# A change to a kernel

A Trainium2 kernel in raw Bass. Each change is traced through the code before it is run; then its result is given, and at the end why.

## The inputs

From the reference program:

~~~python
D_MODEL = 1024
BATCH = 1
SEQ = 512
DEPTH = 1
CHUNK = 64
N_META = 16
LEAD_PAD = 112
QBLOCK = 128
MIX_WIDTH = D_MODEL
RET_HEADS = 4
RET_DIM = MIX_WIDTH // 2 // RET_HEADS
DSA_HEADS = 8
DSA_OUT_DIM = MIX_WIDTH // 2 // DSA_HEADS
DSA_KV_DIM = 128
DSA_QK_DIM = DSA_KV_DIM
IDX_HEADS = 8
IDX_DIM = 64
DSA_TOPK_MAX = 256
ROPE_THETA = 10000.0
PEER_HEADS = 8
PEER_NKEYS = 128
PEER_N_EXPERTS = PEER_NKEYS * PEER_NKEYS
PEER_KEY_DIM = 256
PEER_TOPK = 16
PEER_BLOCK = 128
EPS = 1e-6
NEG = -1e30
SPLIT_SIZES = (RET_HEADS * RET_DIM,) * 4 + (DSA_HEADS * DSA_QK_DIM, DSA_KV_DIM, DSA_KV_DIM,
                                            IDX_HEADS * IDX_DIM, IDX_DIM, IDX_HEADS)
IN_WIDTH = sum(SPLIT_SIZES)
kernel_name = "hybrid_retention_dsa_peer_meta"
_drawn_inputs = setup_inputs
def setup_inputs(seed: int = 0) -> dict:
    key = jax.random.key(seed)
    ks = jax.random.split(key, 12)
    f32 = jnp.float32
    x = jax.random.normal(ks[0], (BATCH, SEQ, D_MODEL), f32)
    meta_tokens = jax.random.normal(ks[1], (N_META, D_MODEL), f32)
    norm_mix = 1.0 + 0.02 * jax.random.normal(ks[2], (DEPTH, D_MODEL), f32)
    w_in = jax.random.normal(ks[3], (DEPTH, D_MODEL, IN_WIDTH), f32) * D_MODEL ** -0.5
    w_uv = jax.random.normal(ks[4], (DEPTH, DSA_HEADS, DSA_KV_DIM, DSA_OUT_DIM), f32) * DSA_KV_DIM ** -0.5
    w_out = jax.random.normal(ks[5], (DEPTH, MIX_WIDTH, D_MODEL), f32) * MIX_WIDTH ** -0.5
    norm_ffn = 1.0 + 0.02 * jax.random.normal(ks[6], (DEPTH, D_MODEL), f32)
    peer_wq = jax.random.normal(ks[7], (DEPTH, D_MODEL, PEER_HEADS, PEER_KEY_DIM), f32) * D_MODEL ** -0.5
    peer_subkeys = jax.random.normal(ks[8], (DEPTH, PEER_HEADS, 2, PEER_NKEYS, PEER_KEY_DIM // 2), f32) * (PEER_KEY_DIM // 2) ** -0.5
    peer_u = jax.random.normal(ks[9], (DEPTH, PEER_N_EXPERTS, D_MODEL), f32) * D_MODEL ** -0.5
    peer_v = jax.random.normal(ks[10], (DEPTH, PEER_N_EXPERTS, D_MODEL), f32) * PEER_HEADS ** -0.5
    norm_final = 1.0 + 0.02 * jax.random.normal(ks[11], (D_MODEL,), f32)
    return {"x": x, "meta_tokens": meta_tokens, "norm_mix": norm_mix, "w_in": w_in,
            "w_uv": w_uv, "w_out": w_out, "norm_ffn": norm_ffn, "peer_wq": peer_wq,
            "peer_subkeys": peer_subkeys, "peer_u": peer_u, "peer_v": peer_v,
            "norm_final": norm_final}
def setup_inputs(seed=0):
    import zlib
    import numpy as np
    out = dict(_drawn_inputs(seed))
    spreads = {}
    factors = {}
    for name, (base, spread) in spreads.items():
        noise = np.random.default_rng([zlib.crc32(name.encode()), seed]).standard_normal(out[name].shape)
        drawn = base * np.exp(spread * noise) if base else spread * noise
        out[name] = __import__('jax').numpy.asarray(drawn.astype(out[name].dtype))
    for name, factor in factors.items():
        out[name] = (out[name] * factor).astype(out[name].dtype)
    return out
~~~

## The kernel

This version passes the check below. Parts that the changes do not touch are left out, as marked.

~~~python
from contextlib import ExitStack
import numpy as np
import concourse.bass as bass
from concourse import mybir
P = 128
D = 1024
KT = D // P
META = 16
FRAMES = 512
NB = FRAMES // P
ROWS = META + FRAMES
CHUNK = 64
# ... lines 13 to 16 left out
PEER_HEADS, NKEYS, PEER_TOPK = 8, 128, 16
# ... lines 18 to 25 left out
U32 = mybir.dt.uint32
ALU = mybir.AluOpType
ACT = mybir.ActivationFunctionType
AX = mybir.AxisListType
# ... lines 30 to 42 left out
MISC_W = 256 + IDX_DIM + IDX_HEADS
FIRST_SPLIT = 4
ROUND_COST = 150
# ... lines 46 to 58 stand in the diff
    out = {}
    for name, d in (("rope128", RET_DIM), ("rope64", IDX_DIM)):
        inv = (f(10000.0) ** (-np.arange(0, d // 2, dtype=f) * f(2.0) / f(d))).astype(f)
# ... lines 62 to 80 left out
    out["iota"] = np.tile(np.arange(P, dtype=f), (P, 1))
    return out
def program(nc, io):
    with ExitStack() as ctx:
        in_phase, lasting = [], []
        def sem(name):
            in_phase.append(nc.alloc_semaphore(name))
            return in_phase[-1]
        def lasting_sem(name):
            lasting.append(nc.alloc_semaphore(name))
            return lasting[-1]
# ... lines 92 to 95 left out
        def sb(name, shape, dt=F32, c=None, side=None):
            return (c or ctx).enter_context(nc.sbuf_tensor(name, shape, dt, side=side))
        def sb_high(name, shape, dt=F32, c=None):
            return sb(name, shape, dt, c, "right")
        ident = sb("ident", [P, P])
        iota = sb("iota", [P, P])
        psum = ctx.enter_context(nc.psum_tensor("psum", [P, 8, 512], F32))
# ... lines 103 to 111 stand in the diff
            with ExitStack() as c:
                st = dict(
                    rq_t=sb("rq_t", [P, RET_HEADS, FRAMES], c=c),
                    rk_t=sb("rk_t", [P, RET_HEADS, ROWS], c=c),
                    rv=sb("rv", [P, NB + 1, 512], c=c),
                    gate=sb("gate", [P, NB, 512], c=c),
# ... lines 118 to 122 left out
                with ExitStack() as c2:
                    hi = sb("h_hi", [P, KT, ROWS], F32R, c=c2)
                    lo = sb("h_lo", [P, KT, ROWS], F32R, c=c2)
                    ws = WeightStream(c2, "in", lasting_sem, sb)
# ... lines 127 to 133 left out
            h2 = mixed
            with ExitStack() as c:
                high = ExitStack()
# ... lines 137 to 163 stand in the diff
def normed_inputs(c, hi, lo, mixed, st, ws, **base):
    spare = st["gate"][0:META].rearrange("p b n -> p (b n)")
    norm_rows(c, mixed, (spare[:, 0:D], spare[:, D:2 * D]), base["io"]["norm_mix"], hi, lo, None, "mix", ws=ws,
              **base)
def norm_rows(c, xs, meta, g_dram, hi, lo, sums, name, nc, io, sem, sb, psum, ident, iota, ws=None, **_):
# ... lines 169 to 173 left out
    ss = sums if sums is not None else sb("ss_" + name, [P, nblk], c=c)
# ... lines 175 to 183 left out
    turned = sem("turned_" + name)
# ... lines 185 to 191 left out
    with nc.Block() as block:
        @block.sync
        def _(sp):
            if meta:
                sp.dma_start(ident[:], io["ident"]).then_inc(ident_in, 16)
                for b in range(NB):
                    sp.dma_start(xs[:, b], io["x"][b * P:(b + 1) * P, :]).then_inc(rows_in[b], 16)
                sp.dma_start(xm, io["meta_tokens"]).then_inc(rows_in[NB], 16)
# ... lines 200 to 203 left out
            if meta:
                sp.dma_start(iota[:], io["iota"]).then_inc(iota_in, 16)
# ... lines 206 to 212 left out
        def _(dve):
            if meta:
                nc.vector.memset(ss[:], 1.0).then_inc(ss_init, 1)
# ... lines 216 to 282 left out
class WeightStream:
    def __init__(self, c, name, sem, sb, ring=WRING):
        self.ring = ring
        self.raw = sb("raw_" + name, [P, RAWRING, 512], c=c)
        self.hi = sb("whi_" + name, [P, ring, 512], F32R, c=c)
        self.lo = sb("wlo_" + name, [P, ring, 512], F32R, c=c)
        self.loaded = [sem(f"w_loaded_{name}{i}") for i in range(RAWRING)]
        self.hi_done = sem("w_hi_" + name)
        self.lo_done = sem("w_lo_" + name)
        self.used = sem("w_used_" + name)
def load_unit(sp, ws, u, pieces):
    if u >= RAWRING:
        sp.wait_ge(ws.lo_done, u - RAWRING + 1)
    at = 0
    for src in pieces:
# ... lines 298 to 327 left out
def project(c, hi, lo, st, mixed, ws, nc, io, sem, sb, psum, ident, **_):
# ... lines 329 to 350 left out
    copied = sem("plain_copied")
    outs = []
    for ci, (name, _, meta) in enumerate(CHUNKS):
# ... lines 354 to 361 left out
    order = list(range(NB))[::-1]
# ... lines 363 to 374 left out
    rounds_at, done, at = [[] for _ in outs], 0, first_round
# ... lines 376 to 381 left out
    def rows(b):
        return META if b == NB else P
# ... lines 384 to 395 left out
    with nc.Block() as block:
# ... lines 397 to 455 left out
        def dve_rotate(dve, i):
            n = nrot[i]
            _, name, b = outs[i]
            r, bank = rows(b), psum[:, i % 4, :]
# ... lines 460 to 546 left out
        def _(act):
            def copy_turned(i):
# ... lines 549 to 551 left out
                bank = psum[:, 4 + n % 2, :]
# ... lines 553 to 565 left out
            def copy_plain(i):
                _, name, b = outs[i]
                wait_output(act, i)
                r, bank = rows(b), psum[:, i % 4, :]
# ... lines 570 to 617 left out
def mixing(c, st, mixed, nc, io, sem, sb, psum, ident, **_):
# ... lines 619 to 640 left out
    def keys(j):
# ... lines 642 to 672 left out
    with nc.Block() as block:
# ... lines 674 to 680 left out
        def _(pe):
# ... lines 682 to 689 left out
            def weigh(h):
                pe.wait_ge(decayed, (h + 1) * (NB + 1))
                for b in range(NB):
                    for j in range(b + 2):
                        m, at = (META if j == 0 else P), b * P - queries(j)
# ... lines 695 to 752 left out
        def _(dve):
# ... lines 754 to 771 left out
            def normalize(h):
                cols = slice(h * P, (h + 1) * P)
# ... lines 774 to 777 left out
                nc.vector.tensor_tensor(mixed[:, :, cols], mixed[:, :, cols], st["gate"][:, :, cols],
                                        ALU.mult)
# ... lines 780 to 850 left out
def output_projection(c, mixed, h2, m_hi, m_lo, ss, wq, ut, nc, io, sem, sb, psum, ident, **_):
# ... lines 852 to 854 left out
    turned = sem("m_turned")
# ... lines 856 to 862 left out
    with nc.Block() as block:
# ... lines 864 to 878 left out
        def _(pe):
# ... lines 880 to 885 left out
            for half in range(2):
                for b in range(NB):
                    n = half * NB + b
                    bank = 4 + n if n < 4 else n - 4
                    for k in range(KT):
# ... lines 891 to 897 left out
                        cols = slice(b * P, (b + 1) * P)
# ... lines 899 to 918 left out
        def _(dve):
# ... lines 920 to 927 left out
            for n in range(2 * NB):
                half, b = divmod(n, NB)
                dve.wait_ge(projected, n + 1)
                bank = 4 + n if n < 4 else n - 4
                cols = slice(half * 512, half * 512 + 512)
                nc.vector.tensor_tensor(h2[:, b, cols], psum[:, bank, :], x[:, b, cols], ALU.add).then_inc(added, 1)
class TileStream:
    def __init__(self, c, name, sem, sb, psum, banks):
        self.raw = sb("ts_raw_" + name, [P, 2, KT, P], c=c)
        self.hi = sb("ts_hi_" + name, [P, 2, KT, P], F32R, c=c)
        self.lo = sb("ts_lo_" + name, [P, 2, KT, P], F32R, c=c)
        self.bank = [psum[:, b, :] for b in banks]
        self.loaded = [sem(f"ts_loaded_{name}{i}") for i in range(2)]
        self.hi_done = sem("ts_hi_" + name)
        self.lo_done = sem("ts_lo_" + name)
        self.product_done = sem("ts_product_" + name)
        self.bank_read = sem("ts_bank_read_" + name)
    def load(self, sp, tiles, n, slot, e, first):
        if not first:
            sp.wait_ge(self.lo_done, n - 1)
        sp.dma_start(self.raw[:, slot], tiles[bass.ds(e, 1)].rearrange("o p k m -> p (o k) m")) \
            .then_inc(self.loaded[slot], 16)
    def split_hi(self, nc, act, n, slot, use, first):
        act.wait_ge(self.loaded[slot], use * 16)
        if not first:
            act.wait_ge(self.product_done, n - 1)
        nc.scalar.activation(self.hi[:, slot], self.raw[:, slot], ACT.Copy).then_inc(self.hi_done, 1)
    def split_lo(self, eng_ops, eng, n, slot):
        eng.wait_ge(self.hi_done, n + 1)
        eng_ops.tensor_tensor(self.lo[:, slot], self.raw[:, slot], self.hi[:, slot].bitcast(F32),
                              ALU.subtract).then_inc(self.lo_done, 1)
    def product(self, nc, pe, x_hi, x_lo, n, slot, first):
        pe.wait_ge(self.lo_done, n + 1)
        if not first:
            pe.wait_ge(self.bank_read, n - 1)
        for k in range(KT):
            last = three_pass(nc, self.bank[slot], self.hi[:, slot, k], self.lo[:, slot, k], x_hi[:, k], x_lo[:, k],
                              k == 0, k == KT - 1)
        last.then_inc(self.product_done, 1)
class UpTiles(TileStream):
    def __init__(self, c, name, sem, sb, psum, banks):
        super().__init__(c, name, sem, sb, psum, banks)
        self.out = sb("ut_out_" + name, [P, 2, FRAMES], c=c)
        self.stored = [sem(f"ut_stored_{name}{i}") for i in range(2)]
        self.sparse_stored = [sem(f"ut_sparse_stored_{name}{i}") for i in range(2)]
    def gelu(self, nc, act, n, slot):
        act.wait_ge(self.product_done, n + 1)
        if n >= 2:
            act.wait_ge(self.stored[slot], 16 * min(n // 2, (NKEYS - RESIDENT) // 2))
            act.wait_ge(self.sparse_stored[slot], 16 * (n // 2))
        nc.scalar.activation(self.out[:, slot], self.bank[slot], ACT.Gelu).then_inc(self.bank_read, 1)
    def store(self, sp, acts_d, acts_s, n, slot):
        sp.wait_ge(self.bank_read, n + 1)
# ... lines 981 to 987 stand in the diff
    STEPS = NG * NB
    K = PEER_TOPK
    sub_keys = sb("sub_keys", [P, SETS, NKEYS], c=c)
# ... lines 991 to 998 left out
    place = sb("place", [P, NB, PEER_HEADS, K], U32, c=c)
    place_half = sb("place_half", [P, 2, PEER_HEADS, K], U32, c=c)
    place_f = sb("place_f", [P, 2, PEER_HEADS, K], c=c)
# ... lines 1002 to 1012 stand in the diff
    step = sem("route_step")
    s_read = sem("s_read")
    cand_done = sem("cand_done")
    cand_read = sem("cand_read")
    centered = sem("centered")
    exped = sem("exped")
# ... lines 1019 to 1026 stand in the diff
    queries, ups, j, t = [], [], G, 0
    for n in range(STEPS):
        q = min(SETS - j, (1, 1, 2, 0)[n % NB])
# ... lines 1030 to 1034 left out
    with nc.Block() as block:
        @block.sync
        def _(sp):
            def load_q(j):
                wq.load(sp, io["peer_wq"], j, j % 2, j, j < 2)
# ... lines 1040 to 1046 stand in the diff
                for j in queries[n]:
                    if j + 2 < SETS:
# ... lines 1049 to 1054 stand in the diff
        def _(pe):
            def query(j):
                wq.product(nc, pe, x_hi, x_lo, j, j % 2, j < 2)
            def scores(n):
# ... lines 1059 to 1061 left out
                if b == 0:
                    pe.wait_ge(wq.bank_read, (g + 1) * G)
# ... lines 1064 to 1079 left out
                    query(j)
                for t in ups[n]:
                    up(t)
# ... lines 1083 to 1096 stand in the diff
                wq.split_hi(nc, act, j, j % 2, j // 2 + 1, j < 2)
            def copy_q(j):
                g, x = divmod(j, G)
                act.wait_ge(wq.product_done, j + 1)
                if g >= 2:
                    act.wait_ge(s_done, (g - 1) * NB)
                nc.scalar.activation(q_t[:, g % 2 * G + x], wq.bank[j % 2], ACT.Copy).then_inc(wq.bank_read, 1)
            def copy_scores(n):
# ... lines 1105 to 1107 left out
                nc.scalar.activation(s[:, n % 2].rearrange("p g m -> p (g m)"), psum[:, 2 + n % 4, :],
                                     ACT.Copy).then_inc(s_copied, 1)
            def split_u(t):
                ut.split_hi(nc, act, t, t % 2, t // 2 + 1, t < 2)
            def finish_up(t):
                ut.gelu(nc, act, t, t % 2)
                split_u(t + 2)
# ... lines 1115 to 1132 left out
            act.wait_ge(centered, NB)
            for b in range(NB):
                nc.scalar.activation(gates[:, b], gates[:, b], ACT.Exp).then_inc(exped, 1)
# ... lines 1136 to 1149 stand in the diff
                steps[0] += 1
                last.then_inc(step, 1)
                dve.wait_ge(step, steps[0])
# ... lines 1153 to 1174 left out
            def hits(b):
# ... lines 1176 to 1179 left out
                for t in range(2):
                    nc.vector.tensor_tensor(
                        hit[:, b % 2, t].rearrange("p h k j -> p (h k) j"),
# ... lines 1183 to 1205 stand in the diff
                top16(G, lambda x: s[:, n % 2, x], lambda x: work[:, x], lambda x: top_v[:, b, g * G + x],
                      lambda x: top_i[:, b, g * G + x], s_read)
                if n:
                    rank_candidates(n - 1)
            dve.wait_ge(ut.lo_done, sel_up)
# ... lines 1211 to 1213 left out
            dve.wait_ge(cand_read, STEPS)
            for b in range(NB):
                nc.vector.tensor_tensor(gates[:, b], best[:, b], best[:, b, :, 0:1].broadcast_to([P, PEER_HEADS, K]),
                                        ALU.subtract).then_inc(centered, 1)
# ... lines 1218 to 1226 left out
            settle(last)
            for b in range(1, NB):
                hits(b)
# ... lines 1230 to 1245 stand in the diff
                ut.split_lo(nc.gpsimd, pool, t, t % 2)
            for n in range(STEPS):
                g, b = divmod(n, NB)
# ... lines 1249 to 1263 left out
            for b in range(NB):
                for t in range(2):
                    pool.wait_ge(hit_done, 2 * b + t + 1)
# ... lines 1267 to 1336 stand in the diff
    c_hi_done = sem("c_hi_done")
    c_lo_done = sem("c_lo_done")
    down_done = sem("down_done")
    bank_done = sem("down_bank_done")
    row_in = [sem(f"sparse_row_in{i}") for i in range(GATHERED)]
    picked_in = [sem(f"sparse_act_in{i}") for i in range(2)]
    weighed = sem("sparse_weighed")
# ... lines 1344 to 1347 left out
    def rows_by(e):
        return min(SLOTS, max(0, e - FIRST_ROW) * SLOTS // (NKEYS - FIRST_ROW - RING))
    def kept_at(n):
        return n - FIRST_KEPT
# ... lines 1352 to 1388 stand in the diff
                dve.wait_ge(up_gate_in[k % 2], 16 * (k // 2 + 1))
# ... lines 1390 to 1396 stand in the diff
                nc.vector.tensor_tensor(dn.coef[:, e % 2], dn.act_in[:, i], dn.gate_in[:, i], ALU.mult).then_inc(coef_done, 1)
            def low(e):
# ... lines 1399 to 1411 stand in the diff
                into = acc[:, NB - 1] if j % 2 else dn.more[:]
                dve.wait_ge(row_in[r], 16 * (j // GATHERED + 1))
                if j >= 2:
# ... lines 1415 to 1433 stand in the diff
                    keep(n)
                if n >= LEAD and (n - LEAD) % 2:
                    low((n - LEAD) // 2)
            dve.wait_ge(ut.product_done, NKEYS)
            nc.vector.memset(dn.more[:], 0.0).then_inc(more_zero, 1)
# ... lines 1439 to 1447 left out
            dve.wait_ge(row_added, SLOTS)
            nc.vector.tensor_tensor(acc[:, NB - 1], acc[:, NB - 1], dn.more[:], ALU.add).then_inc(acc_done, 1)
            for n in range(OUTS):
                b, half = divmod(n, 2)
                cols = slice(half * 512, half * 512 + 512)
                dve.wait_ge(bank_done, n + 1)
# ... lines 1454 to 1471 stand in the diff
                    b, half = divmod(n, 2)
                    cols, dcols = slice(b * P, (b + 1) * P), slice(half * 512, half * 512 + 512)
                    last = three_pass(nc, psum[:, n, :], dn.c_hi[:, i, cols], dn.c_lo[:, i, cols],
                                      dn.v_hi[:, i, dcols], dn.v_lo[:, i, dcols], first, final)
                    if final:
# ... lines 1477 to 1495 stand in the diff
                for i in range(RING):
                    down(it * RING + i, i, False, False)
            for i in range(RING):
# ... lines 1499 to 1510 stand in the diff
                ut.gelu(nc, act, R + n, n % 2)
            def next_split(n):
                if n + 2 < TILES:
# ... lines 1514 to 1539 stand in the diff
                    split_down((n - LEAD) // 2)
            for e in range(EARLY, NKEYS):
                split_down(e)
            load_root_table(nc, sb, c, "down", ident)
            for at, b in enumerate([NB - 1] + list(range(DENSE_BLOCKS))):
                act.wait_ge(acc_done, 1 + 2 * at)
                nc.scalar.activation(dn.rows[:, 0], acc[:, b], ACT.Square,
                                     accum_out=ss[:, b:b + 1]).then_inc(squared, 1)
# ... lines 1548 to 1575 stand in the diff
                if n + 2 < TILES:
                    ut.load(sp, io["peer_u"], R + n + 2, n % 2, R + n + 2, False)
# ... lines 1578 to 1613 stand in the diff
            for i in range(2):
                pool.wait_ge(ut.sparse_stored[i], 16 * (NKEYS // 2))
            for j in range(BODY):
# ... lines 1617 to 1625 left out
def final_norm(c, h, ss, g, g_in, nc, io, sem, sb, **_):
# ... lines 1627 to 1633 left out
    with nc.Block() as block:
        @block.sync
        def _(sp):
            for b in range(NB):
                sp.wait_ge(scaled, b + 1)
                sp.dma_start(io["out"][b * P:(b + 1) * P, :], y[:, b]).then_inc(stored, 16)
            sp.wait_ge(stored, 16 * NB)
        @block.scalar
        def _(act):
            act.wait_ge(mean_done, 1)
            nc.scalar.activation(rstd[:], ss[:], ACT.Sqrt).then_inc(root, 1)
        @block.vector
        def _(dve):
            nc.vector.tensor_scalar(ss[:], ss[:], 1.0 / D, EPS, ALU.mult, ALU.add).then_inc(mean_done, 1)
            dve.wait_ge(root, 1)
            newton_rstd(nc, dve, sb, sem, c, "final", rstd[:], ss[:], rstd_done)
            dve.wait_ge(g_in, 16)
            for b in range(NB):
                nc.vector.scalar_tensor_tensor(out=y[:, b], in0=h[:, b], scalar=rstd[:, b:b + 1], in1=g[:],
                                               op0=ALU.mult, op1=ALU.mult).then_inc(scaled, 1)
# ... lines 1654 to 1671 left out
def kernel(**inputs):
# ... lines 1673 to 1676 left out
    io = {k: nc.dram_tensor("in_" + k, v.shape, F32, kind="ExternalInput").ap() for k, v in arrays.items()}
    io["out"] = nc.dram_tensor("out", (FRAMES, D), F32, kind="ExternalOutput").ap()
# ... lines 1679 to 1681 left out
~~~

## The check

Each version is built for the chip and then run in the instruction-level simulator with its race detector on. The run must end, and the outputs must be finite and agree with the reference within bounds. A version can fail by a data race, a semaphore race, a deadlock, NaN or inf, wrong values, a read of memory that it has not written, or a refusal by the build. The simulator fills memory that was never written with NaN and refuses most reads of bytes that still belong to an earlier tile.

## Change 1, to the kernel above

~~~diff
--- before.py
+++ after.py
@@ -46,13 +46,12 @@
 WRING = 16
 RAWRING = 4
 ROUTE_TILES = 24
-RESIDENT = 32
+RESIDENT = 16
 DENSE_BLOCKS = NB - 1
 DENSE = DENSE_BLOCKS * P
 SLOTS = PEER_HEADS * PEER_TOPK
-HALF_CHUNK = 64
-PIECES = 8
-GATE_STORES = DENSE // HALF_CHUNK * PIECES
+ZERO_COLS = 1536
+ZERO_STORES = P * DENSE // ZERO_COLS
 def tables():
     f = np.float32
     pos = np.concatenate([np.arange(META, ROWS), np.arange(META)]).astype(f)
@@ -103,9 +102,7 @@
         gates_d = nc.dram_tensor("gate_map", (NKEYS, P, DENSE), F32, kind="Internal").ap()
         acts_d = nc.dram_tensor("up_acts", (NKEYS - RESIDENT, P, DENSE), F32, kind="Internal").ap()
         acts_s = nc.dram_tensor("up_acts_sparse", (NKEYS, P, P), F32, kind="Internal").ap()
-        gates_stored = [lasting_sem(f"gates_stored{i}") for i in range(2)]
-        base = dict(nc=nc, io=io, sem=sem, sb=sb, psum=psum, ident=ident, iota=iota, gates_d=gates_d, acts_d=acts_d, acts_s=acts_s,
-                    gates_stored=gates_stored)
+        base = dict(nc=nc, io=io, sem=sem, sb=sb, psum=psum, ident=ident, iota=iota, gates_d=gates_d, acts_d=acts_d, acts_s=acts_s)
         with ExitStack() as rows_ctx:
             mixed = sb("mixed", [P, NB, D], c=rows_ctx)
             ss_final = sb("ss_final", [P, NB], c=rows_ctx)
@@ -137,27 +134,25 @@
                 x_hi = sb_high("x_hi", [P, KT, FRAMES], F32R, c=high)
                 x_lo = sb_high("x_lo", [P, KT, FRAMES], F32R, c=high)
                 ut = UpTiles(high, "u", lasting_sem, sb_high, psum, (6, 7))
-                sparse = dict(v_row=sb("sparse_v_row", [P, SLOTS], U32, c=c), act_at=sb("sparse_act_at", [P, SLOTS], U32, c=c),
-                              gate=sb("sparse_gate", [P, SLOTS], c=c))
-                with ExitStack() as c2:
-                    picks = [sb(n, [P, DENSE], c=c2) for n in ("i1_t", "i2_t", "g_t")]
-                    with ExitStack() as c3:
-                        wq = TileStream(c3, "wq", lasting_sem, sb, psum, (0, 1))
-                        ss = sb("ss_ffn", [P, NB], c=c3)
-                        with ExitStack() as c4:
-                            output_projection(c4, mixed, h2, x_hi, x_lo, ss, wq, ut, **base)
-                        with ExitStack() as c4:
-                            norm_rows(c4, h2, None, io["norm_ffn"], x_hi, x_lo, ss, "ffn", **base)
-                        with ExitStack() as c4:
-                            route(c4, x_hi, x_lo, *picks, sparse, wq, ut, **base)
-                    with ExitStack() as c3:
-                        gm = GateTiles(c3, sb)
+                places = dict(v_row=sb("v_row", [P, SLOTS], U32, c=c), act_at=sb("act_at", [P, SLOTS], U32, c=c),
+                              gate_at=sb("gate_at", [P, DENSE_BLOCKS, SLOTS], U32, c=c))
+                gates = sb("gates", [P, NB, PEER_HEADS, PEER_TOPK], c=c)
+                zeroed = lasting_sem("gates_zeroed")
+                with ExitStack() as c3:
+                    wq = TileStream(c3, "wq", lasting_sem, sb, psum, (0, 1))
+                    ss = sb("ss_ffn", [P, NB], c=c3)
+                    with ExitStack() as c4:
+                        output_projection(c4, mixed, h2, x_hi, x_lo, ss, wq, ut, **base)
+                    with ExitStack() as c4:
+                        norm_rows(c4, h2, None, io["norm_ffn"], x_hi, x_lo, ss, "ffn", **base)
+                    with ExitStack() as c4:
+                        route(c4, x_hi, x_lo, places, gates, zeroed, wq, ut, **base)
                 high.close()
                 g_final = sb_high("g_final", [P, D], c=c)
                 g_final_in = lasting_sem("g_final_in")
                 with ExitStack() as c2:
                     dn = DownTiles(c2, sb, sb_high)
-                    experts(c2, x_hi, x_lo, h2, *picks, sparse, ut, gm, dn, ss_final, g_final, g_final_in, **base)
+                    experts(c2, x_hi, x_lo, h2, places, gates, zeroed, ut, dn, ss_final, g_final, g_final_in, **base)
                 with ExitStack() as c2:
                     final_norm(c2, h2, ss_final, g_final, g_final_in, **base)
             nc.clear_and_free_semaphores(in_phase + lasting)
@@ -981,7 +976,7 @@
         if n < NKEYS - RESIDENT:
             sp.dma_start(acts_d[n], self.out[:, slot, 0:DENSE]).then_inc(self.stored[slot], 16)
         sp.dma_start(acts_s[n], self.out[:, slot, DENSE:FRAMES]).then_inc(self.sparse_stored[slot], 16)
-def route(c, x_hi, x_lo, i1_t, i2_t, g_t, sparse, wq, ut, nc, io, sem, sb, psum, ident, iota, acts_d, acts_s, **_):
+def route(c, x_hi, x_lo, places, gates, zeroed, wq, ut, nc, io, sem, sb, psum, ident, iota, gates_d, acts_d, acts_s, **_):
     G = 4
     SETS = 2 * PEER_HEADS
     NG = SETS // G
@@ -1002,11 +997,12 @@
     idx_f = sb("idx_f", [P, 2, PEER_HEADS, 2, K], c=c)
     hit = sb("hit", [P, 2, 2, PEER_HEADS, K, K], c=c)
     picked = sb("picked", [P, 2, 2, PEER_HEADS, K], c=c)
-    gates = sb("gates", [P, NB, PEER_HEADS, K], c=c)
+    zeros = sb("zeros", [P, ZERO_COLS], c=c)
     gsum = sb("gate_sum", [P, NB, PEER_HEADS], c=c)
-    act_row = sb("act_row", [P, SLOTS], c=c)
+    expert = sb("expert", [P, SLOTS], c=c)
     diag = sb("frame_diag", [P, P], c=c)
-    frame = sb("frame", [P, 1], c=c)
+    frame = sb("frame", [P, NB], c=c)
+    zeros_done = sem("zeros_done")
     keys_in = sem("keys_in")
     s_done = sem("s_done")
     s_copied = sem("s_copied")
@@ -1019,8 +1015,7 @@
     hit_done = sem("hit_done")
     mul_done = sem("mul_done")
     picked_done = sem("picked_done")
-    turned = sem("picked_turned")
-    copied = sem("picked_copied")
+    placed = sem("placed")
     steps = [0]
     SEL = 3
     sel_up = ROUTE_TILES - SEL * NB
@@ -1040,7 +1035,10 @@
             def next_up(t):
                 ut.load(sp, io["peer_u"], t + 2, t % 2, t + 2, False)
                 ut.store(sp, acts_d, acts_s, t, t % 2)
+            def store_zeros(x):
+                sp.dma_start(gates_d.rearrange("e p f -> e (p f)")[:, x * ZERO_COLS:(x + 1) * ZERO_COLS], zeros[:]).then_inc(zeroed, 16)
             sp.dma_start(sub_keys[:], io["sub_keys"]).then_inc(keys_in, 16)
+            sp.wait_ge(zeros_done, 1)
             for j in range(2, G + 2):
                 load_q(j)
             for n in range(STEPS):
@@ -1049,6 +1047,8 @@
                         load_q(j + 2)
                 for t in ups[n]:
                     next_up(t)
+                for x in range(n * ZERO_STORES // STEPS, (n + 1) * ZERO_STORES // STEPS):
+                    store_zeros(x)
             for t in range(sel_up, ROUTE_TILES):
                 next_up(t)
         @block.tensor
@@ -1083,14 +1083,6 @@
             for b in range(NB):
                 for x in range(SEL):
                     up(sel_up + SEL * b + x)
-                if b >= DENSE_BLOCKS:
-                    continue
-                pe.wait_ge(picked_done, b + 1)
-                flat = "p h k -> p (h k)"
-                bank = psum[:, 2 + b % 4]
-                nc.tensor.transpose(bank[:, 0:P], picked[:, b % 2, 0].rearrange(flat), ident[:])
-                nc.tensor.transpose(bank[:, P:2 * P], picked[:, b % 2, 1].rearrange(flat), ident[:])
-                nc.tensor.transpose(bank[:, 2 * P:3 * P], gates[:, b].rearrange(flat), ident[:]).then_inc(turned, 1)
         @block.scalar
         def _(act):
             def split_q(j):
@@ -1136,14 +1128,6 @@
             for b in range(NB):
                 for x in range(SEL):
                     finish_up(sel_up + SEL * b + x)
-                if b >= DENSE_BLOCKS:
-                    continue
-                act.wait_ge(turned, b + 1)
-                cols = slice(b * P, (b + 1) * P)
-                bank = psum[:, 2 + b % 4, :]
-                nc.scalar.activation(i1_t[:, cols], bank[:, 0:P], ACT.Copy)
-                nc.scalar.activation(i2_t[:, cols], bank[:, P:2 * P], ACT.Copy)
-                nc.scalar.activation(g_t[:, cols], bank[:, 2 * P:3 * P], ACT.Copy).then_inc(copied, 1)
         @block.vector
         def _(dve):
             def settle(last):
@@ -1183,23 +1167,28 @@
                         place_f[:, t].rearrange("p h k -> p (h k)").unsqueeze(2).broadcast_to([P, PEER_HEADS * K, K]),
                         iota[:, 0:K].unsqueeze(1).broadcast_to([P, PEER_HEADS * K, K]), ALU.is_equal).then_inc(hit_done, 1)
             def sums(b):
-                if b >= 2:
-                    dve.wait_ge(turned, b - 1)
                 for t in range(2):
                     dve.wait_ge(mul_done, 2 * b + t + 1)
                     last = nc.vector.tensor_reduce(picked[:, b % 2, t], hit[:, b % 2, t], AX.X, ALU.add)
                 last.then_inc(picked_done, 1)
                 dve.wait_ge(picked_done, b + 1)
-            def sparse_places():
-                i1, i2 = (picked[:, (NB - 1) % 2, t].rearrange("p h k -> p (h k)") for t in range(2))
-                nc.vector.tensor_copy(sparse["gate"][:], gates[:, NB - 1].rearrange("p h k -> p (h k)"))
-                nc.vector.scalar_tensor_tensor(out=sparse["v_row"][:], in0=i1, scalar=float(NKEYS), in1=i2,
-                                               op0=ALU.mult, op1=ALU.add)
-                nc.vector.scalar_tensor_tensor(out=act_row[:], in0=i2, scalar=float(P), in1=i1,
-                                               op0=ALU.mult, op1=ALU.add)
-                settle(nc.vector.tensor_tensor(diag[:], ident[:], iota[:], ALU.mult))
-                settle(nc.vector.tensor_reduce(frame[:], diag[:], AX.X, ALU.add))
-                nc.vector.tensor_scalar(sparse["act_at"][:], act_row[:], float(P), frame[:, 0:1], ALU.mult, ALU.add)
+            def addresses(b):
+                i1, i2 = (picked[:, b % 2, t].rearrange("p h k -> p (h k)") for t in range(2))
+                if b >= DENSE_BLOCKS:
+                    nc.vector.scalar_tensor_tensor(out=places["v_row"][:], in0=i1, scalar=float(NKEYS), in1=i2,
+                                                   op0=ALU.mult, op1=ALU.add)
+                nc.vector.scalar_tensor_tensor(out=expert[:], in0=i2, scalar=float(P), in1=i1,
+                                               op0=ALU.mult, op1=ALU.add).then_inc(placed, 1)
+                dve.wait_ge(placed, b + 1)
+                if b < DENSE_BLOCKS:
+                    nc.vector.tensor_scalar(places["gate_at"][:, b], expert[:], float(DENSE), frame[:, b:b + 1],
+                                            ALU.mult, ALU.add)
+                else:
+                    nc.vector.tensor_scalar(places["act_at"][:], expert[:], float(P), frame[:, 0:1], ALU.mult, ALU.add)
+            settle(nc.vector.tensor_tensor(diag[:], ident[:], iota[:], ALU.mult))
+            settle(nc.vector.tensor_reduce(frame[:, 0:1], diag[:], AX.X, ALU.add))
+            for b in range(1, NB):
+                nc.vector.tensor_scalar(frame[:, b:b + 1], frame[:, 0:1], float(P * b), None, ALU.add)
             for n in range(STEPS):
                 g, b = divmod(n, NB)
                 dve.wait_ge(s_copied, n + 1)
@@ -1230,16 +1219,18 @@
                 for x in range(2, SEL + 1):
                     low_u(sel_up + SEL * (b - 1) + x)
                 sums(b - 1)
+                addresses(b - 1)
                 low_u(sel_up + SEL * b + 1)
             for x in range(2, SEL):
                 low_u(sel_up + SEL * (NB - 1) + x)
             sums(NB - 1)
             low_u(ROUTE_TILES)
-            sparse_places()
+            addresses(NB - 1)
         @block.gpsimd
         def _(pool):
             def low_q(j):
                 wq.split_lo(nc.gpsimd, pool, j, j % 2)
+            nc.gpsimd.memset(zeros[:], 0.0).then_inc(zeros_done, 1)
             for j in range(2, G + 1):
                 low_q(j)
             for t in ups[0][1:]:
@@ -1267,70 +1258,47 @@
                     nc.gpsimd.tensor_tensor(hit[:, b % 2, t], hit[:, b % 2, t],
                                             idx_f[:, b % 2, :, t].unsqueeze(2).broadcast_to([P, PEER_HEADS, K, K]),
                                             ALU.mult).then_inc(mul_done, 1)
-GATE_STEP, BANKROWS, PARTS = 16, 4, 3
-class GateTiles:
-    def __init__(self, c, sb):
-        self.stage = sb("gate_stage", [P, 2, NKEYS, HALF_CHUNK], c=c)
-        self.iota_b = sb("iota_b", [P, NKEYS], BF16, c=c)
-        self.g_b = sb("g_part_b", [P, PARTS, DENSE], BF16, c=c)
-        self.g_f = sb("g_part_f", [P, PARTS - 1, DENSE], c=c)
-        self.rest = sb("g_rest", [P, DENSE], c=c)
-        self.twice = sb("key_twice", [P, 2, DENSE, 2], BF16, c=c)
-        self.g_twice = sb("g_twice", [P, PARTS, DENSE, 2], BF16, c=c)
-        self.one1 = sb("one1", [P, 2, GATE_STEP, NKEYS], BF16, c=c)
-        self.one2 = sb("one2", [P, GATE_STEP, NKEYS], BF16, c=c)
-        self.val2 = sb("val2", [P, 2, PARTS, GATE_STEP, NKEYS], BF16, c=c)
 class DownTiles:
     RING = 4
+    RAW = 8
     GATHERED = 8
     def __init__(self, c, sb, sb_high):
         self.resident = sb("resident_coef", [P, RESIDENT, DENSE], c=c)
         self.up_gate = sb("up_gate", [P, 2, DENSE], c=c)
-        self.v_raw = sb("v_raw", [P, self.RING, D], c=c)
+        self.v_raw = sb("v_raw", [P, self.RAW, D], c=c)
         self.v_hi = sb("v_hi", [P, self.RING, D], F32R, c=c)
         self.v_lo = sb("v_lo", [P, self.RING, D], F32R, c=c)
         self.c_hi = sb("c_hi", [P, self.RING, DENSE], F32R, c=c)
         self.c_lo = sb("c_lo", [P, self.RING, DENSE], F32R, c=c)
         self.rows = sb_high("sparse_rows", [P, self.GATHERED, D], c=c)
-        self.act_in = sb_high("act_in", [P, self.RING, DENSE], c=c)
-        self.gate_in = sb_high("gate_in", [P, self.RING, DENSE], c=c)
+        self.act_in = sb_high("act_in", [P, self.RAW, DENSE], c=c)
+        self.gate_in = sb_high("gate_in", [P, self.RAW, DENSE], c=c)
         self.coef = sb_high("coef", [P, 2, DENSE], c=c)
         self.more = sb_high("sparse_more", [P, D], c=c)
         self.picked = sb_high("sparse_act", [P, SLOTS], c=c)
         self.weight = sb_high("sparse_weight", [P, SLOTS], c=c)
-def experts(c, x_hi, x_lo, acc, i1_t, i2_t, g_t, sparse, ut, gm, dn, ss, g_final, g_final_in, nc, io, sem, sb, psum, ident, iota, gates_d,
-            acts_d, acts_s, gates_stored, **_):
+def experts(c, x_hi, x_lo, acc, places, gates, zeroed, ut, dn, ss, g_final, g_final_in, nc, io, sem, sb, psum, ident, iota, gates_d,
+            acts_d, acts_s, **_):
     R = ROUTE_TILES
     TILES = NKEYS - R
     FIRST_KEPT = TILES - RESIDENT
-    STEP = GATE_STEP
-    PAIRS = NKEYS // 2
-    chunks = DENSE // HALF_CHUNK
-    STEPS = DENSE // STEP
-    inner = HALF_CHUNK // STEP
-    piece = NKEYS // PIECES
-    banks = STEP // BANKROWS
-    RING, GATHERED = dn.RING, dn.GATHERED
+    RING, RAW, GATHERED = dn.RING, dn.RAW, dn.GATHERED
     BODY = GATHERED
     FIRST_ROW = 10
     OUTS = 2 * DENSE_BLOCKS
     EARLY = RING
     LEAD = TILES - 2 * EARLY
-    assert STEPS % 2 == 0 and STEPS + PIECES < FIRST_KEPT and FIRST_KEPT < LEAD
+    assert FIRST_KEPT < LEAD
+    per_head = SLOTS // PEER_HEADS
     order = list(range(NKEYS - RESIDENT, NKEYS)) + list(range(NKEYS - RESIDENT))
     ndense = NB - DENSE_BLOCKS
     assert ndense == 1
-    g_split = sem("g_split")
-    spread = sem("twice_done")
-    one2_done = sem("one2_done")
-    hot_done = sem("one_hots_done")
-    mapped = sem("rows_mapped")
-    staged = sem("staged")
+    scattered = [sem(f"gates_scattered{b}") for b in range(DENSE_BLOCKS)]
     up_gate_in = [sem(f"up_gate_in{i}") for i in range(2)]
     kept = sem("coef_kept")
-    v_in = [sem(f"d_v_in{i}") for i in range(RING)]
-    act_in = [sem(f"d_act_in{i}") for i in range(RING)]
-    gate_in = [sem(f"d_gate_in{i}") for i in range(RING)]
+    v_in = [sem(f"d_v_in{i}") for i in range(RAW)]
+    act_in = [sem(f"d_act_in{i}") for i in range(RAW)]
+    gate_in = [sem(f"d_gate_in{i}") for i in range(RAW)]
     v_hi_done = sem("v_hi_done")
     v_lo_done = sem("v_lo_done")
     coef_done = sem("coef_done")
@@ -1352,37 +1320,6 @@
     with nc.Block() as block:
         @block.vector
         def _(dve):
-            def split_gates():
-                nc.vector.tensor_copy(gm.g_b[:, 0], g_t[:]).then_inc(g_split, 1)
-                dve.wait_ge(g_split, 1)
-                nc.vector.tensor_copy(gm.g_f[:, 0], gm.g_b[:, 0]).then_inc(g_split, 1)
-                dve.wait_ge(g_split, 2)
-                nc.vector.tensor_tensor(gm.rest[:], g_t[:], gm.g_f[:, 0], ALU.subtract).then_inc(g_split, 1)
-                dve.wait_ge(g_split, 3)
-                nc.vector.tensor_copy(gm.g_b[:, 1], gm.rest[:]).then_inc(g_split, 1)
-                dve.wait_ge(g_split, 4)
-                nc.vector.tensor_copy(gm.g_f[:, 1], gm.g_b[:, 1]).then_inc(g_split, 1)
-                dve.wait_ge(g_split, 5)
-                nc.vector.tensor_tensor(gm.g_b[:, 2], gm.rest[:], gm.g_f[:, 1], ALU.subtract).then_inc(g_split, 1)
-                dve.wait_ge(g_split, 6)
-            def one_hots(n, par):
-                tokens = slice(n * STEP, (n + 1) * STEP)
-                def pairs(tile):
-                    return tile.rearrange("p n (q t) -> p n q t", t=2)
-                def token(tile):
-                    return tile[:, tokens].unsqueeze(2).broadcast_to([P, STEP, PAIRS, 2])
-                if n:
-                    dve.wait_ge(hot_done, n)
-                keys = gm.iota_b[:].rearrange("p (q t) -> p q t", t=2).unsqueeze(1).broadcast_to([P, STEP, PAIRS, 2])
-                nc.vector.tensor_tensor(pairs(gm.one2[:]), keys, token(gm.twice[:, 1]), ALU.is_equal).then_inc(one2_done, 1)
-                if n >= 2:
-                    dve.wait_ge(mapped, (n - 1) * banks)
-                nc.vector.tensor_tensor(pairs(gm.one1[:, par]), keys, token(gm.twice[:, 0]), ALU.is_equal)
-                dve.wait_ge(one2_done, n + 1)
-                for x in range(PARTS):
-                    last = nc.vector.tensor_tensor(pairs(gm.val2[:, par, x]), pairs(gm.one2[:]), token(gm.g_twice[:, x]),
-                                                   ALU.mult)
-                last.then_inc(hot_done, 1)
             def keep(n):
                 k = kept_at(n)
                 dve.wait_ge(ut.bank_read, R + n + 1)
@@ -1390,7 +1327,7 @@
                 nc.vector.tensor_tensor(dn.resident[:, k], ut.out[:, n % 2, 0:DENSE], dn.up_gate[:, k % 2],
                                         ALU.mult).then_inc(kept, 1)
             def product(e):
-                i, use = e % RING, (e - RESIDENT) // RING + 1
+                i, use = e % RAW, (e - RESIDENT) // RAW + 1
                 dve.wait_ge(act_in[i], 16 * use)
                 dve.wait_ge(gate_in[i], 16 * use)
                 dve.wait_ge(c_lo_done, e - 1)
@@ -1399,13 +1336,14 @@
                 i = e % RING
                 raw_c = dn.resident[:, e] if e < RESIDENT else dn.coef[:, e % 2]
                 dve.wait_ge(v_hi_done, e + 1)
-                nc.vector.tensor_tensor(dn.v_lo[:, i], dn.v_raw[:, i], dn.v_hi[:, i].bitcast(F32), ALU.subtract).then_inc(v_lo_done, 1)
+                nc.vector.tensor_tensor(dn.v_lo[:, i], dn.v_raw[:, e % RAW], dn.v_hi[:, i].bitcast(F32), ALU.subtract).then_inc(v_lo_done, 1)
                 dve.wait_ge(c_hi_done, e + 1)
                 nc.vector.tensor_tensor(dn.c_lo[:, i], raw_c, dn.c_hi[:, i].bitcast(F32), ALU.subtract).then_inc(c_lo_done, 1)
             def weigh(body):
                 cols = slice(body * BODY, (body + 1) * BODY)
                 dve.wait_ge(picked_in[body % 2], 16 * BODY * (body // 2 + 1))
-                nc.vector.tensor_tensor(dn.weight[:, cols], dn.picked[:, cols], sparse["gate"][:, cols], ALU.mult).then_inc(weighed, 1)
+                nc.vector.tensor_tensor(dn.weight[:, cols], dn.picked[:, cols],
+                                        gates[:, NB - 1].rearrange("p h k -> p (h k)")[:, cols], ALU.mult).then_inc(weighed, 1)
                 dve.wait_ge(weighed, body + 1)
             def add_row(j):
                 r = j % GATHERED
@@ -1415,19 +1353,8 @@
                     dve.wait_ge(row_added, j - 1)
                 nc.vector.scalar_tensor_tensor(out=into, in0=dn.rows[:, r], scalar=dn.weight[:, j:j + 1], in1=into,
                                                op0=ALU.mult, op1=ALU.add).then_inc(row_added, 1)
-            nc.vector.tensor_copy(gm.iota_b[:], iota[:])
-            split_gates()
-            for x, src in enumerate((i1_t, i2_t)):
-                for t in range(2):
-                    nc.vector.tensor_copy(gm.twice[:, x, :, t], src[:]).then_inc(spread, 1)
-            for x in range(PARTS):
-                for t in range(2):
-                    nc.vector.tensor_copy(gm.g_twice[:, x, :, t], gm.g_b[:, x]).then_inc(spread, 1)
             ut.split_lo(nc.vector, dve, R + 1, 1)
-            dve.wait_ge(spread, 4 + 2 * PARTS)
             for n in range(TILES):
-                if n < STEPS:
-                    one_hots(n, n % 2)
                 if n + 2 < TILES:
                     ut.split_lo(nc.vector, dve, n + (R + 2), n % 2)
                 if n >= FIRST_KEPT:
@@ -1454,18 +1381,6 @@
                 nc.vector.tensor_tensor(acc[:, b, cols], psum[:, n, :], acc[:, b, cols], ALU.add).then_inc(acc_done, 1)
         @block.tensor
         def _(pe):
-            def rows(n, par, first):
-                pe.wait_ge(hot_done, n + 1)
-                for r in range(STEP):
-                    q, at = divmod(r, BANKROWS)
-                    if at == 0 and not first:
-                        pe.wait_ge(staged, n * banks - (banks - 1 - q))
-                    out = psum[:, q, at * P:(at + 1) * P]
-                    for x in range(PARTS):
-                        last = nc.tensor.matmul(out, gm.one1[:, par, r], gm.val2[:, par, x, r], start=x == 0,
-                                                stop=x == PARTS - 1)
-                    if at == BANKROWS - 1:
-                        last.then_inc(mapped, 1)
             def down(e, i, first, final):
                 pe.wait_ge(c_lo_done, e + 1)
                 for n in range(OUTS):
@@ -1477,19 +1392,9 @@
                         last.then_inc(bank_done, 1)
                 if not final:
                     last.then_inc(down_done, 1)
-            ut.product(nc, pe, x_hi, x_lo, R, 0, False)
-            for par in range(2):
-                ut.product(nc, pe, x_hi, x_lo, R + par + 1, 1 - par, False)
-                rows(par, par, par == 0)
-            with pe.Fori(1, STEPS // 2) as it:
+            with pe.Fori(0, TILES // 2) as it:
                 for par in range(2):
-                    ut.product(nc, pe, x_hi, x_lo, it * 2 + (R + par + 1), 1 - par, False)
-                    rows(it * 2 + par, par, False)
-            with pe.Fori(STEPS // 2, TILES // 2 - 1) as it:
-                for par in range(2):
-                    ut.product(nc, pe, x_hi, x_lo, it * 2 + (R + par + 1), 1 - par, False)
-            ut.product(nc, pe, x_hi, x_lo, R + TILES - 1, 1, False)
-            pe.wait_ge(staged, STEPS * banks)
+                    ut.product(nc, pe, x_hi, x_lo, it * 2 + (R + par), par, False)
             for i in range(RING):
                 down(i, i, i == 0, False)
             with pe.Fori(1, NKEYS // RING - 1) as it:
@@ -1499,12 +1404,6 @@
                 down(NKEYS - RING + i, i, False, i == RING - 1)
         @block.scalar
         def _(act):
-            def copy_rows(n, at, par):
-                for q in range(banks):
-                    act.wait_ge(mapped, n * banks + (q + 1))
-                    nc.scalar.activation(
-                        gm.stage[:, par, :, bass.ds(at + q * BANKROWS, BANKROWS)].rearrange("p i n -> p n i"),
-                        psum[:, q, :].rearrange("p (n i) -> p n i", i=NKEYS), ACT.Copy).then_inc(staged, 1)
             def finish_up(n):
                 if n >= FIRST_KEPT + 2:
                     act.wait_ge(kept, kept_at(n) - 1)
@@ -1514,26 +1413,17 @@
                     ut.split_hi(nc, act, R + n + 2, n % 2, (R + n) // 2 + 2, False)
             def split_down(e):
                 i = e % RING
-                act.wait_ge(v_in[i], 16 * (e // RING + 1))
+                act.wait_ge(v_in[e % RAW], 16 * (e // RAW + 1))
                 if e >= RING:
                     act.wait_ge(down_done, e - RING + 1)
-                nc.scalar.activation(dn.v_hi[:, i], dn.v_raw[:, i], ACT.Copy).then_inc(v_hi_done, 1)
+                nc.scalar.activation(dn.v_hi[:, i], dn.v_raw[:, e % RAW], ACT.Copy).then_inc(v_hi_done, 1)
                 if e < RESIDENT:
                     act.wait_ge(kept, e + 1)
                     nc.scalar.activation(dn.c_hi[:, i], dn.resident[:, e], ACT.Copy).then_inc(c_hi_done, 1)
                 else:
                     act.wait_ge(coef_done, e - RESIDENT + 1)
                     nc.scalar.activation(dn.c_hi[:, i], dn.coef[:, e % 2], ACT.Copy).then_inc(c_hi_done, 1)
-            finish_up(0)
-            next_split(0)
-            for n in range(STEPS):
-                ch = n // inner
-                finish_up(n + 1)
-                if n % inner == 0 and ch >= 2:
-                    act.wait_ge(gates_stored[ch % 2], 16 * PIECES * (ch // 2))
-                copy_rows(n, n % inner * STEP, ch % 2)
-                next_split(n + 1)
-            for n in range(STEPS + 1, TILES):
+            for n in range(TILES):
                 finish_up(n)
                 next_split(n)
                 if n >= LEAD and (n - LEAD) % 2 == 0:
@@ -1548,28 +1438,22 @@
                 act.wait_ge(squared, at + 1)
         @block.sync
         def _(sp):
-            def store_gates(ch, x):
-                if x == 0:
-                    sp.wait_ge(staged, (ch + 1) * inner * banks)
-                i2 = slice(x * piece, (x + 1) * piece)
-                sp.dma_start(gates_d[i2, :, ch * HALF_CHUNK:(ch + 1) * HALF_CHUNK].rearrange("i p n -> p i n"),
-                             gm.stage[:, ch % 2, i2]).then_inc(gates_stored[ch % 2], 16)
             def load_up_gate(n):
                 k = kept_at(n)
                 if k == 0:
-                    for i in range(2):
-                        sp.wait_ge(gates_stored[i], 16 * GATE_STORES // 2)
+                    for b in range(DENSE_BLOCKS):
+                        sp.wait_ge(scattered[b], 16 * SLOTS)
                 if k >= 2:
                     sp.wait_ge(kept, k - 1)
                 sp.dma_start(dn.up_gate[:, k % 2], gates_d[R + n]).then_inc(up_gate_in[k % 2], 16)
             def load_v(e):
-                if e >= RING:
-                    sp.wait_ge(v_lo_done, e - RING + 1)
-                sp.dma_start(dn.v_raw[:, e % RING], io["peer_v"][:, order[e]]).then_inc(v_in[e % RING], 16)
+                if e >= RAW:
+                    sp.wait_ge(v_lo_done, e - RAW + 1)
+                sp.dma_start(dn.v_raw[:, e % RAW], io["peer_v"][:, order[e]]).then_inc(v_in[e % RAW], 16)
             def load_coef(e):
-                i = e % RING
-                if e - RESIDENT >= RING:
-                    sp.wait_ge(coef_done, e - RESIDENT - RING + 1)
+                i = e % RAW
+                if e - RESIDENT >= RAW:
+                    sp.wait_ge(coef_done, e - RESIDENT - RAW + 1)
                 sp.dma_start(dn.act_in[:, i], acts_d[order[e]]).then_inc(act_in[i], 16)
                 sp.dma_start(dn.gate_in[:, i], gates_d[order[e]]).then_inc(gate_in[i], 16)
             for n in range(TILES):
@@ -1578,36 +1462,42 @@
                 if FIRST_KEPT <= n + 1 < TILES:
                     load_up_gate(n + 1)
                 if n == LEAD - 2:
-                    for e in range(RING):
+                    for e in range(RAW):
                         load_v(e)
-                if inner <= n < STEPS:
-                    ch, x = divmod(n - inner, inner)
-                    for y in range(PIECES // inner):
-                        store_gates(ch, x * (PIECES // inner) + y)
-                elif STEPS <= n < STEPS + PIECES:
-                    store_gates(chunks - 1, n - STEPS)
                 ut.store(sp, acts_d, acts_s, R + n, n % 2)
             sp.wait_ge(ut.product_done, NKEYS)
             sp.dma_start(g_final[:], io["norm_final"][0:1, :].broadcast_to([P, D])).then_inc(g_final_in, 16)
-            for e in range(RING, NKEYS):
+            for e in range(RAW, NKEYS):
                 load_v(e)
                 if e >= RESIDENT:
                     load_coef(e)
         @block.gpsimd
         def _(pool):
             v_rows = io["peer_v"].rearrange("a b d -> (a b) d")
-            places = acts_s.rearrange("e p f -> (e p f)").unsqueeze(1)
+            gate_cells = gates_d.rearrange("e p f -> (e p f)").unsqueeze(1)
+            act_cells = acts_s.rearrange("e p f -> (e p f)").unsqueeze(1)
             def gather_row(j):
                 r = j % GATHERED
                 if j >= GATHERED:
                     pool.wait_ge(row_added, j - GATHERED + 1)
                 nc.gpsimd.indirect_dma_start(
                     dn.rows[:, r], None, v_rows,
-                    bass.IndirectOffsetOnAxis(sparse["v_row"][:, j:j + 1], 0)).then_inc(row_in[r], 16)
+                    bass.IndirectOffsetOnAxis(places["v_row"][:, j:j + 1], 0)).then_inc(row_in[r], 16)
             def gather_act(j):
                 nc.gpsimd.indirect_dma_start(
-                    dn.picked[:, j:j + 1], None, places,
-                    bass.IndirectOffsetOnAxis(sparse["act_at"][:, j:j + 1], 0)).then_inc(picked_in[j // BODY % 2], 16)
+                    dn.picked[:, j:j + 1], None, act_cells,
+                    bass.IndirectOffsetOnAxis(places["act_at"][:, j:j + 1], 0)).then_inc(picked_in[j // BODY % 2], 16)
+            def scatter_gate(b, j):
+                nc.gpsimd.indirect_dma_start(
+                    gate_cells, bass.IndirectOffsetOnAxis(places["gate_at"][:, b, j:j + 1], 0),
+                    gates[:, b].rearrange("p h k -> p (h k)")[:, j:j + 1], None, compute_op=ALU.add).then_inc(scattered[b], 16)
+            pool.wait_ge(zeroed, 16 * ZERO_STORES)
+            for h in range(PEER_HEADS):
+                for b in range(DENSE_BLOCKS):
+                    if h:
+                        pool.wait_ge(scattered[b], 16 * per_head * h)
+                    for k in range(per_head):
+                        scatter_gate(b, h * per_head + k)
             pool.wait_ge(ut.product_done, NKEYS)
             for j in range(GATHERED // 2):
                 gather_row(j)
~~~

### Trace

1. Hunks in order.
- Constants: RESIDENT 32 to 16, ZERO_COLS 1536, ZERO_STORES = 128*384/1536 = 32; the gate-store constants go.
- Program: `gates_stored` and the `i1_t/i2_t/g_t` picks go; `places`, `gates` and the lasting semaphore `zeroed` come; `GateTiles` goes.
- route, tiles: `zeros` (6144 bytes), `expert`, a four-column `frame`, `zeros_done`, `placed`.
- route, SP and Pool: a memset of `zeros`, and 32 stores into `gates_d`.
- route, PE and ACT: the transposes into banks 2 to 5 and their copies go.
- route, DVE: `sparse_places` becomes `addresses(b)`; the `turned` wait in `sums` goes.
- DownTiles: `v_raw`, `act_in`, `gate_in` get RAW = 8 slots; the last two are on the right side.
- experts: one-hot work goes on DVE, PE, ACT and SP; ring indices become RAW; Pool issues accumulating scatters.

2. Zero fill. `gates_d.rearrange("e p f -> e (p f)")` is [128, 49152]. Steps n = 0, 7, 15 issue stores 0-1, 14-15, 30-31, so all 32 column blocks are covered. `sp.wait_ge(zeros_done, 1)` follows the first Pool instruction, which waits on nothing. `pool.wait_ge(zeroed, 16 * ZERO_STORES)` asks for 512, the full total, so no partial count can pass it.

3. Is `zeros` freed while stores still read it? Its bytes can fall to `dn` tiles. Pool waits `zeroed` before scattering; SP waits `scattered[b], 16 * SLOTS` at n = 87, before `up_gate` and before `load_v` at n = LEAD - 2 = 94. DVE `keep` waits `up_gate_in`, and ACT's `split_down` waits `v_in` and `kept`. Every left-side writer therefore follows `zeroed`.

4. Addresses. `expert` = i2*128 + i1; the cell is expert*384 + frame + 128b, at most 6,291,455, below 2^24 and exact in fp32. Layout (e, p, f) matches. `placed` reaches b+1 before `expert` is read. `frame[:, 0:1]` is settled; columns 1 to 3 are written long before use, with settled instructions after them on the same engine. The removed `turned` wait guarded PE reads of `picked`; those reads are removed, and `addresses(b)` reads on DVE, with its `placed` wait covering those reads before a later `sums` on that engine.

5. Scatter collisions. Within one DMA the 128 partitions have distinct frames, so distinct cells, as the Trainium skill's DMA page demands of an accumulating scatter. Blocks differ by 128b. Across heads, the same expert may recur: `pool.wait_ge(scattered[b], 16 * per_head * h)` waits 256, 512, and so on, each the full count so far. Within one head the 16 candidates are distinct key pairs. No two unordered accumulates name one cell.

6. PE and PSUM. `Fori(0, 52)` runs products 24 to 127, slot par, with R even. `down` uses banks 0 to 5, `ut` 6 and 7. The dropped `staged` wait guarded ACT reads of banks 0 to 3 that no longer occur.

7. Residency. FIRST_KEPT = 104 - 16 = 88, LEAD = 96. Tile R+88 = 112 is the first not stored densely, and `order[0]` = 112. `gelu` caps `stored` at 56 per slot, which matches 112 dense stores. `load_v(8)` waits `v_lo_done` 1, which DVE raises at n = 97 through slot 0's early split. `load_coef(24)` waits `coef_done` 1. `product(16)` needs `load_coef(16)`, which needs `low(8)`. No cycle appears.

8. Right-side placement. `high.close()` frees `x_hi`, `x_lo` and `ut` while experts still uses them, so the new tiles overlay them. Depths from the right edge, taking the printed tiles as a stack: x_hi 0-16384, x_lo to 32768, ut.raw to 40960, hi to 49152, lo to 57344, ut.out 57344-61440.
Old overlay: g_final 4096, rows to 36864, act_in to 43008, gate_in to 49152, coef to 52224, more to 56320, picked and weight to 57344. It stopped exactly short of `ut.out`.
New overlay: act_in 36864-49152, gate_in 49152-61440, coef to 64512, more to 68608, picked and weight to 69632. So `gate_in` now covers `ut.out`.

9. Which slots meet? Both tiles have the same lowest address, A. `out[0]` sparse columns are A+1536 to A+2048; `out[1]` sparse columns A+3584 to A+4096. `gate_in` slot 1 is A+1536 to A+3072, slot 2 A+3072 to A+4608. Slot 1 overwrites the source of tile 126's sparse store, slot 2 that of tile 127's.

10. Is the store finished by then? SP issues the last `sp.dma_start(acts_s[n], self.out[:, slot, DENSE:FRAMES])` and then waits only `ut.product_done, NKEYS`, which PE raises. That wait protects x, raw, hi and lo, but says nothing of the store's read of `out`. `load_coef(17)` writes slot 1 after `load_v(17)` waits `v_lo_done` 10, that is `low(9)`. `low(9)` waits `v_hi_done` and `c_hi_done`; `split_down(9)` waits `v_in`, `down_done` 6 and `kept` 10. None of these waits `sparse_stored` of tile 126. `gelu` for tile 126 waits only the earlier 63 stores of its slot.

11. Does Pool's wait close it? `pool.wait_ge(ut.sparse_stored[i], 16 * (NKEYS // 2))` covers both, and reaches DVE first through `weigh`, via `picked_in`. `rows_by(e)` is zero up to e = 10, so rows would begin after `low(9)`. The DVE loop itself (lines 1439 to 1447) is left out. On the printed lines there is no path.

12. Does the queue order it? Both DMAs go out on SP. The Trainium skill's DMA page says completion is not FIFO per issuing engine, and that within one queue of one SDMA engine a later descriptor's completion implies only that an earlier one finished reading. That would favour this write-after-read on matching engines, but it is no semaphore, and whether the detector credits it is not stated.

13. DVE and ACT uses of `out`: `keep(103)` precedes `low(9)` on DVE, and the last gelu precedes the store through `bank_read`. Only the DMA read is open.

14. Space. In experts, the left side holds about 105,472 bytes of `dn` plus about 22 KiB, and the right 69,632: near 197,000 of about 212,800. route grows by about 2.5 KiB net, and its total cannot be formed from printed lines.

15. Weighing. Scatter, zero fill and ring arithmetic close. The one opening is `gate_in` slots 1 and 2 over `ut.out` with no completion wait for the last sparse stores. The order is likely right in time but not enforced by a semaphore. The forecast is a data race, with real doubt because of queue order and the unseen DVE lines.

Verdict before the run: it fails with a data race (chance of passing: 45 in 100).

### Result

The version passed the check. It also gave the right result on a Trainium2 chip.

## Why change 1 passed

A near version deadlocked:

~~~text
DeadlockException: Deadlock detected!
simulate(): machine quiescent with 6 timeline(s) still parked — deadlock:
  The program has branches, so an instruction said to be still to come may never run.
  Core 0: PL is stuck at I-11457 (RegisterMove, just before kernel.py:1491): gates_zeroed (Sem117) is 128 and must be >= 512. Everything found on this core that adds to it has run; SP I-4612 (DMACopy, kernel.py:1039) is the last in program order.
[cut]
~~~

From that version to this one:

~~~diff
--- before.py
+++ after.py
@@ -1048,6 +1048,6 @@
                 for t in ups[n]:
                     next_up(t)
-                if n % 2 == 0 and n // 2 < ZERO_STORES:
-                    store_zeros(n // 2)
+                for x in range(n * ZERO_STORES // STEPS, (n + 1) * ZERO_STORES // STEPS):
+                    store_zeros(x)
             for t in range(sel_up, ROUTE_TILES):
                 next_up(t)
~~~

The place most easily broken is the zero fill that must precede the accumulating scatters. Pool asks for the full total, `pool.wait_ge(zeroed, 16 * ZERO_STORES)`. With `ZERO_STORES = P * DENSE // ZERO_COLS` = 128·384/1536 = 32, that is 512. The passing loop, `range(n * ZERO_STORES // STEPS, (n + 1) * ZERO_STORES // STEPS)`, issues two stores in each of 16 steps: 32 stores, 512 increments, and all 49152 columns of each row of `gates_d`.

The near version issued a store only where `n % 2 == 0 and n // 2 < ZERO_STORES`. Over 16 steps that is 8 stores, 8·16 = 128, exactly the message: `gates_zeroed` "is 128 and must be >= 512", with every increment found having run. Pool stays parked there, so no scatter starts and `sp.wait_ge(scattered[b], 16 * SLOTS)` cannot be met.

The deciding rule comes from the code and the message: the increments issued must add up to the count awaited. The Trainium skill's DMA page adds that only the full 16 per DMA means its data has landed. Waiting for 128 instead would have left 24 of 32 blocks unzeroed under an add (not run).

The trace in hindsight. Step 2 counted the stores correctly and closed the real risk. Step 10 went wrong. The overlap found in steps 8 and 9 is right: `gate_in` slots 1 and 2 cover the sparse columns of `ut.out`. Step 10 listed that `split_down(9)` waits `v_in`, then concluded that nothing ordered the store's read, without asking which DMA raises that semaphore.

`load_v(9)` is issued on SP after the last `sp.dma_start(acts_s[n], self.out[:, slot, DENSE:FRAMES])`, and both span 128 partitions, so all 16 engines. Its completion leads through `v_hi_done`, `low(9)` and `v_lo_done` 10 to `load_coef(17)`; slot 2 follows likewise.

The Trainium skill's DMA page says that, within one queue of an SDMA engine, when a later descriptor completes an earlier one has finished reading. Only a read needed protecting here. Step 12 quoted that rule, but applied it to the overwriting DMA rather than to this awaited one. The named race is thus closed by the printed lines together with that rule; that the checker credits it this way is likely. Steps 13 and 15, which call the store's read open, inherit the error of step 10. Step 1 also has a small slip that decides nothing: the removed transposes ran only for `b` below `DENSE_BLOCKS` = 3, so `2 + b % 4` gave banks 2 to 4, not 2 to 5.

To carry over. When a fill is spread over loop steps, multiply the stores actually issued by their increment and compare with the awaited total. When a freed tile is still read by a DMA, look for a later DMA on the same queue and engines whose full completion is awaited before the overwrite.
